# A change to a kernel

A Trainium2 kernel in raw Bass. Each change is traced through the code before it is run; then its result is given, and at the end why.

## The inputs

From the reference program:

~~~python
D_MODEL = 1024
BATCH = 1
SEQ = 512
DEPTH = 1
HG_HEADS = 8
HG_DK = 128
HG_DV = 128
HG_CHUNK = 64
RET_HEADS = 4
RET_DK = 256
RET_DV = 512
RET_CHUNK = 128
ROPE_BASE = 10000.0
PEER_HEADS = 8
PEER_NKEYS = 128
PEER_N_EXPERTS = PEER_NKEYS * PEER_NKEYS
PEER_QDIM = 256
PEER_HALF = PEER_QDIM // 2
PEER_TOPK = 16
PEER_BLOCK = 128
NORM_EPS = 1e-6
IN_SIZES = (HG_HEADS * HG_DK, HG_HEADS * HG_DK, HG_HEADS * HG_DV, HG_HEADS * HG_DV,
            RET_HEADS * RET_DK, RET_HEADS * RET_DK, RET_HEADS * RET_DV, RET_HEADS * RET_DV,
            D_MODEL, D_MODEL)
IN_WIDTH = (2 * HG_HEADS * HG_DK + 2 * HG_HEADS * HG_DV + 2 * RET_HEADS * RET_DK
            + 2 * RET_HEADS * RET_DV + 2 * D_MODEL)
CHUNK = 64
Q_BLOCK = 128
MIX = D_MODEL
W_LRU = MIX // 2
LRU_BLOCKS = 8
LRU_BW = W_LRU // LRU_BLOCKS
LRU_C = 8.0
CONV_A = 4
SB_HEADS = 4
SB_DH = MIX // 4 // SB_HEADS
SB_W = SB_HEADS * SB_DH
DF_HEADS = 4
DF_DV = MIX // 4 // DF_HEADS
DF_DQK = DF_DV // 2
CONV_FF = 3
def setup_inputs(seed=0):
    out = dict(first_inputs(seed))
    for name, value in second_inputs(seed + 1).items():
        if name != "x":
            out[name + "_2"] = value
    return out
def setup_inputs(seed=0):
    import zlib
    import numpy as np
    out = dict(_drawn_inputs(seed))
    spreads = {}
    factors = {'hg_norm_w': 3.133,
     'norm1_g_2': 3.236,
     'conv_a_b_2': 8.264,
     'b_rgate_2': 35.489,
     'b_igate_2': 33.208,
     'lam_k1_2': 8.0,
     'subln_g_2': 28.252,
     'norm2_g_2': 11.278,
     'conv_ff_b_2': 23.251,
     'final_g_2': 22.973}
    for name, (base, spread) in spreads.items():
        noise = np.random.default_rng([zlib.crc32(name.encode()), seed]).standard_normal(out[name].shape)
        drawn = base * np.exp(spread * noise) if base else spread * noise
        out[name] = __import__('jax').numpy.asarray(drawn.astype(out[name].dtype))
    for name, factor in factors.items():
        out[name] = (out[name] * factor).astype(out[name].dtype)
    return out
~~~

## The kernel

This version passes the check below. Parts that the changes do not touch are left out, as marked.

~~~python
import numpy as np
import concourse.bass as bass
from concourse import mybir
F32 = mybir.dt.float32
F32R = mybir.dt.float32r
U32 = mybir.dt.uint32
ACT = mybir.ActivationFunctionType
ALU = mybir.AluOpType
AX = mybir.AxisListType
P = 128
D = 1024
T = 512
KT = D // P
TT = T // P
EPS = 1e-6
HG_HEADS, HG_DK = 8, 128
RET_HEADS, RET_DK, RET_DV = 4, 256, 512
# ... lines 18 to 27 stand in the diff
FF = 2816
FF_TILES = FF // P
LAM_INIT = 0.8 - 0.6 * float(np.exp(-0.3 * 0))
LEVELS = [0, 64, 32, 16, 8, 4, 2, 1]
VEC = {}
_at = 0
for _name, _n in (("norm_mix", 8), ("bounds", 16), ("hg_norm", 8), ("norm_ffn", 8), ("final", 8),
# ... lines 35 to 40 left out
TAB = {}
# ... lines 42 to 51 left out
RAW = 4
class Count:
# ... lines 54 to 58 left out
    def due(self, sem, n=1, back=0):
        self.base[sem.name] = self.base.get(sem.name, 0) + n
        value = least = self.base[sem.name] - back
        for reg, deltas, first in self.loops:
            step = deltas.get(sem.name, 0)
            if step:
                value = value + reg * step
                least += step * first
        assert least >= 0 or isinstance(value, int), sem.name
        return max(value, 0) if isinstance(value, int) else value
    def once(self, body, *args):
        before = dict(self.base)
# ... lines 71 to 81 left out
    def repeat(self, n, body):
        self.once(body, 0)
        if n > 1:
            self.loop(1, n, body)
def build(nc, x, weights, vectors, tables, keys, lru_gates, out):
    top = nc.sbuf_base + (-nc.sbuf_base) % 64
    limit = nc.sbuf_usable_end
    def place(name, shape, at, dtype=F32):
        size = int(np.prod(shape[1:])) * 4
        assert top + at + size <= limit, (name, top + at + size, limit)
        return nc.alloc_sbuf_tensor_at(name, shape, dtype, offset=top + at)
    KB = 1024
    w_raw = place("w_raw", [P, RAW, 1024], 0)
    w_hi = place("w_hi", [P, 2, 1024], 16 * KB, F32R)
    w_lo = place("w_lo", [P, 2, 1024], 24 * KB, F32R)
    h_hi = place("h_hi", [P, KT, T], 32 * KB, F32R)
    h_lo = place("h_lo", [P, KT, T], 48 * KB, F32R)
    X0 = 64 * KB
    resid = place("resid", [P, KT, T], X0)
    SMALL = 80 * KB
# ... lines 102 to 107 stand in the diff
    vec = place("vec", [P, N_VEC], SMALL + 10 * KB + 832)
    TAB0 = SMALL + 10 * KB + 832 + 4 * N_VEC + (-4 * N_VEC) % 64
    tab = place("tab", [P, TAB["cos"][0]], TAB0)
    A0 = TAB0 + 4 * TAB["cos"][0]
    A0 += -A0 % 32
    def v(name, i=0, n=1):
        return vec[:, VEC[name][0] + i:VEC[name][0] + i + n]
# ... lines 115 to 143 left out
    ga = place("gate_a", [P, 8, T], A0 + 16 * KB)
    gb = place("gate_b", [P, 8, T], A0 + 32 * KB)
    or_hi = place("o_ret_hi", [P, 16, T], W0, F32R)
    or_lo = [place("o_ret_lo0", [P, 8, T], X0, F32R), place("o_ret_lo1", [P, 8, T], A0, F32R)]
# ... lines 148 to 154 stand in the diff
    S1 = A0 + 96 * KB
    top_s = place("top_s", [P, 16, TOPK], S1)
    top_u = place("top_u", [P, 16, TOPK], S1 + KB, U32)
    top_f = place("top_f", [P, 16, TOPK], S1 + 2 * KB)
    best_s = place("best_s", [P, PEER_HEADS, TOPK], S1 + 3 * KB)
    best_u = place("best_u", [P, CHOICES], S1 + 3 * KB + 512, U32)
    row_u = place("row_u", [P, 2, CHOICES], S1 + KB, U32)
    row_f = place("row_f", [P, 2, CHOICES], S1 + 4 * KB)
# ... lines 163 to 169 stand in the diff
    in2 = place("in2", [P, 16, T], A0)
    val2 = place("val2", [P, TT, 512], A0 + 32 * KB)
    mix_hi = place("mix_hi", [P, 8, T], A0 + 40 * KB, F32R)
    mix_lo = place("mix_lo", [P, 8, T], A0 + 56 * KB, F32R)
    B0 = A0 + 72 * KB
# ... lines 175 to 190 left out
    final = place("final", [P, KT, T], A0)
    bank = [nc.alloc_psum_tensor(f"bank{n}", [P, T], F32) for n in range(8)]
    gates = nc.dram_tensor("gates", (T // STAGED_TOKENS, NKEYS, NKEYS, STAGED_TOKENS), F32, kind="Internal").ap()
    def sem(name):
        return nc.alloc_semaphore(name)
# ... lines 196 to 201 left out
    distance_in, gates_out, out_done = (sem(n) for n in (
        "distance_in", "gates_out", "out_done"))
    hi_split, split_done, hot_gated = (sem(n) for n in (
        "hi_split", "split_done", "hot_gated"))
    tile_done, pair_used, sq_used, lev_done, far_done, o_done = (sem(n) for n in (
        "tile_done", "pair_used", "sq_used", "lev_done", "far_done", "o_done"))
    ret_s_done, ret_o_done, score_done, turned, batch_done, lru_gate_done = (sem(n) for n in (
# ... lines 209 to 211 left out
    acc_read_act, acc_read_dve, tok_read = (sem(n) for n in (
        "acc_read_act", "acc_read_dve", "tok_read"))
    act_step, sq_done, root_done, bounds_exp, logf_done, head_ready = (sem(n) for n in (
        "act_step", "sq_done", "root_done", "bounds_exp", "logf_done", "head_ready"))
    far_q_exp, lev_exp, att_far, o_read, rvh_ready, ret_o_read = (sem(n) for n in (
        "far_q_exp", "lev_exp", "att_far", "o_read", "rvh_ready", "ret_o_read"))
    score_read, scores_copied, best_exp, gate_read, ew_hi_ready, lam_exp = (sem(n) for n in (
        "score_read", "scores_copied", "best_exp", "gate_read", "ew_hi_ready", "lam_exp"))
    lam_ready, lru_gate_read, lru_decays, lru_root, lru_gelu, sb_ln = (sem(n) for n in (
        "lam_ready", "lru_gate_read", "lru_decays", "lru_root", "lru_gelu", "sb_ln"))
    sb_exp, df_exp, df_pt_read, df_o_read = (sem(n) for n in (
        "sb_exp", "df_exp", "df_pt_read", "df_o_read"))
    dve_step, eps_set, ones_set, h_ready, bounds_shifted, f_done = (sem(n) for n in (
# ... lines 225 to 230 stand in the diff
        "hot_ready", "weighted", "ew_ready", "x_added", "resid_ready", "lam_abs"))
    softplus_done, conv_done, lru_var, mixed_ready, sb_z_read, sb_sp_ready = (sem(n) for n in (
        "softplus_done", "conv_done", "lru_var", "mixed_ready", "sb_z_read", "sb_sp_ready"))
    sb_tail_read, sb_w_ready, sb_o_read, df_s_read, df_max, df_p_ready = (sem(n) for n in (
        "sb_tail_read", "sb_w_ready", "sb_o_read", "df_s_read", "df_max", "df_p_ready"))
    ff_silu, ff_ready, down_read, final_done = (sem(n) for n in (
        "ff_silu", "ff_ready", "down_read", "final_done"))
    START, at = {}, 0
    for name, n in STREAM:
        START[name] = at
        at += n
    START["end"] = at
    ACT_READ, at = {}, 0
# ... lines 244 to 249 left out
    def f32(t):
        return t.bitcast(F32)
# ... lines 252 to 254 left out
    def _(sp):
# ... lines 256 to 264 left out
        def load_run(first, n):
            def four(i):
# ... lines 267 to 290 left out
        def group(g):
            first = START["experts"] + g * (2 * GROUP)
            def four(i):
# ... lines 294 to 297 left out
            def four_values(i):
                for s in range(RAW):
                    load(first + GROUP + i * RAW + s, s)
            c.repeat(GROUP // RAW, four_values)
        c.once(group, 1)
        c.loop(2, NKEYS // GROUP, group)
        rest = N_STREAM - START["in_2"]
# ... lines 305 to 313 stand in the diff
        one_col = ones[:, 0:1]
        pool.wait_ge(ones_set, c.due(ones_set))
        def split(slot):
            pair = slot % 2
            pool.wait_ge(raw_loaded[slot], c.due(raw_loaded[slot], 16))
            pool.wait_ge(tile_done, c.due(tile_done, 1, back=2))
            nc.gpsimd.tensor_tensor(w_hi[:, pair, :], w_raw[:, slot, :], one_col.to_broadcast((P, 1024)), ALU.mult).then_inc(hi_split, 1)
            pool.wait_ge(hi_split, c.due(hi_split))
            nc.gpsimd.tensor_tensor(w_lo[:, pair, :], w_raw[:, slot, :], f32(w_hi[:, pair, :]), ALU.subtract).then_inc(split_done, 1)
            pool.wait_ge(split_done, c.due(split_done))
        def four(i):
            for s in range(RAW):
# ... lines 326 to 344 stand in the diff
    @block.tensor
    def _(pe):
        c = Count(pe, pe_passed)
        mm = nc.tensor.matmul
        def settle():
            pe.wait_ge(acc_read_act, c.due(acc_read_act, 0))
            pe.wait_ge(acc_read_dve, c.due(acc_read_dve, 0))
            pe.wait_ge(tok_read, c.due(tok_read, 0))
        def three(out_, hi, lo, rhs_hi, rhs_lo, first, last):
            mm(out_, hi, rhs_hi, start=first, stop=False)
            mm(out_, hi, rhs_lo, start=False, stop=False)
            return mm(out_, lo, rhs_hi, start=False, stop=last)
        def tile_fm(p, rhs_hi, rhs_lo, acc, first=True, last=True):
            pe.wait_ge(split_done, c.due(split_done))
            for k in range(KT):
                col = slice(k * P, (k + 1) * P)
                ins = three(acc, w_hi[:, p, col], w_lo[:, p, col], rhs_hi[:, k, :], rhs_lo[:, k, :],
                            first and k == 0, last and k == KT - 1)
            ins.then_inc(tile_done, 1)
        def tiles_fm(n, rhs_hi, rhs_lo, read):
            def two(i):
                for p in range(2):
                    pe.wait_ge(read, c.due(read, 1, back=2))
                    tile_fm(p, rhs_hi, rhs_lo, bank[p][:])
            c.repeat(n // 2, two)
# ... lines 370 to 375 stand in the diff
                pe.wait_ge(split_done, c.due(split_done))
                for k2 in range(2):
                    k = 2 * j + k2
                    col = slice(k2 * 512, k2 * 512 + 512)
                    for tt in range(TT):
                        tok = slice(tt * P, tt * P + P)
                        o = bank[2 + tt][:]
                        mm(o, h_hi[:, k, tok], w_hi[:, j % 2, col], start=k == 0, stop=False)
                        mm(o, h_hi[:, k, tok], w_lo[:, j % 2, col], start=False, stop=False)
                        ins = mm(o, h_lo[:, k, tok], w_hi[:, j % 2, col], start=False, stop=k == KT - 1)
                ins.then_inc(tile_done, 1)
        def dense_tm(groups):
            settle()
# ... lines 389 to 400 stand in the diff
            if part == 0:
                pe.wait_ge(acc_read_act, c.due(acc_read_act, 1, back=2))
                pe.wait_ge(split_done, c.due(split_done))
            for k in (2 * part, 2 * part + 1):
                col = slice(k * P, (k + 1) * P)
                ins = three(acc, w_hi[:, p, col], w_lo[:, p, col], h_hi[:, k, :], h_lo[:, k, :], k == 0, k == KT - 1)
            if part == 3:
                ins.then_inc(tile_done, 1)
        def hgrn_head(i, p):
            def level(lhs, rhs, l):
                pe.wait_ge(lev_read, c.due(lev_read, 1, back=2))
                for j in range(TT):
                    tok = slice(j * P, j * P + P)
                    ins = mm(bank[2 + l % 2][:, tok], lhs[:, tok], rhs[:, tok], start=j == 0, stop=j == TT - 1)
# ... lines 415 to 430 left out
            for j in range(TT):
                ins = mm(bank[6][:, j * P:T], head_v[p][:, j, :], att[:, j * 640:j * 640 + T - j * P], start=j == 0, stop=j == TT - 1)
# ... lines 433 to 445 left out
        def ret_head(i):
            pe.wait_ge(rot_ready, c.due(rot_ready))
            for j in range(TT):
                pe.wait_ge(ret_att, c.due(ret_att, 1, back=2))
                for k in range(2):
                    ins = mm(bank[2 + j % 2][:, 0:T - j * P], rot_k[:, k, j * P:j * P + P], rot_q[:, k, j * P:T],
# ... lines 452 to 456 left out
            for m in range(4):
                pe.wait_ge(ret_o_read, c.due(ret_o_read, 1, back=2))
                for j in range(TT):
                    ins = mm(bank[4 + m % 2][:, j * P:T], rvh[:, j, m * P:m * P + P], ratt[:, j * 512:j * 512 + T - j * P],
                             start=j == 0, stop=j == TT - 1)
                ins.then_inc(ret_o_done, 1)
            for m in range(4):
# ... lines 464 to 466 left out
                mm(bank[6][:], ones[:], sq[:, m % 2, :], start=m == 0, stop=m == 3).then_inc(sq_used, 1)
# ... lines 468 to 472 left out
        dense_fm(16, h_hi, h_lo, acc_read_act)
        pe.wait_ge(gated, c.due(gated, 16))
        settle()
        def two_deep(i):
            for n in range(2):
                pe.wait_ge(acc_read_dve, c.due(acc_read_dve, 1, back=2))
# ... lines 479 to 489 stand in the diff
            pe.wait_ge(score_read, c.due(score_read, 4, back=4))
            for n in range(16):
                ins = mm(bank[2 + n // 4][:, n % 4 * P:n % 4 * P + P], peer_q[:, n, tt * P:tt * P + P], sub_keys[:, n, :],
                         start=n % 4 == 0, stop=n % 4 == 3)
            ins.then_inc(score_done, 1)
        pe.wait_ge(score_read, c.due(score_read, 0))
        def turn():
            pe.wait_ge(chosen_done, c.due(chosen_done))
            for n in range(3):
# ... lines 499 to 515 stand in the diff
            gate_lot()
        tiles_fm(GROUP - sum(FIRST_KEYS), h_hi, h_lo, acc_read_act)
        pe.wait_ge(gate_read, c.due(gate_read, 0))
        def expert_values():
            for half in range(2):
                banks = [bank[(2 + half * 4 + m) % 8] for m in range(4)]
                pe.wait_ge(x_added, c.due(x_added, 4, back=8))
                pe.wait_ge(acc_read_act, c.due(acc_read_act, 0))
                def values(i, first, last):
                    for p in range(2):
                        pe.wait_ge(split_done, c.due(split_done))
                        for e in range(2):
                            pe.wait_ge(ew_ready, c.due(ew_ready))
                            for m in range(4):
                                col = slice(e * 512 + m * P, e * 512 + m * P + P)
                                ins = three(banks[m][:], w_hi[:, p, col], w_lo[:, p, col], ew_hi[:, e, :], ew_lo[:, e, :],
                                            first and p == 0 and e == 0, last and p == 1 and e == 1)
                            ins.then_inc(pair_used if e == 0 else tile_done, 1)
# ... lines 534 to 538 left out
        def group(g):
            pe.wait_ge(x_added, c.due(x_added, 0))
            dense_fm(GROUP, h_hi, h_lo, acc_read_act)
            expert_values()
        c.once(group, 1)
        c.loop(2, NKEYS // GROUP, group)
# ... lines 545 to 552 stand in the diff
            pe.wait_ge(lru_gate_read, c.due(lru_gate_read, 2, back=2))
            mm(bank[6][:], lru_w[:, n, :], lru[n % 2][:], start=True, stop=True)
            mm(bank[7][:], lru_w[:, 4 + n, :], lru[n % 2][:], start=True, stop=True).then_inc(lru_gate_done, 1)
            tiles_fm(2, h_hi, h_lo, acc_read_act)
        dense_tm(1)
        settle()
# ... lines 559 to 568 left out
        def sb_tails(h):
            pe.wait_ge(sb_sp_ready, c.due(sb_sp_ready, TT))
            for j in range(TT):
                pe.wait_ge(sb_tail_read, c.due(sb_tail_read, 1, back=2))
                acc = bank[j % 2]
                for j2 in range(j, TT):
                    ins = mm(acc[:, (j2 - j) * P:T - j * P], t_("later") if j2 == j else ones[:], sbw[:, j2, 0:T - j2 * P],
                             start=j2 == j, stop=j2 == TT - 1)
                ins.then_inc(sb_tail_done, 1)
        def sb_out(h):
# ... lines 579 to 581 left out
            for j in range(TT):
                ins = mm(bank[6][head_row(h), j * P:T], val2[:, j, h * 64:h * 64 + 64], sbw[:, j, 0:T - j * P],
# ... lines 584 to 591 left out
        def df_turn(h, i):
            pe.wait_ge(df_p_ready, c.due(df_p_ready))
            pe.wait_ge(df_pt_read, c.due(df_pt_read, 1, back=1))
            for j in range(i + 1):
                ins = nc.tensor.transpose(bank[4][:, j * P:j * P + P], dfp[:, j * P:j * P + P], t_("identity"))
            ins.then_inc(df_pt_done, 1)
        def df_out(h):
# ... lines 599 to 601 left out
            for j in range(TT):
                ins = mm(bank[7][head_row(h), j * P:T], val2[:, j, 256 + h * 64:256 + h * 64 + 64], dfpt[:, j, j * P:T],
# ... lines 604 to 608 left out
        for h in range(SB_HEADS):
# ... lines 610 to 618 left out
            df_logits(h, 3)
            df_turn(h, 2)
            sb_out(h)
# ... lines 622 to 632 stand in the diff
            for p in range(2):
                pe.wait_ge(split_done, c.due(split_done))
                for n in range(KT):
                    col = slice(n * P, n * P + P)
                    ins = three(bank[n][:], w_hi[:, p, col], w_lo[:, p, col], one(ff_hi, i * 2 + p), one(ff_lo, i * 2 + p),
                                first and p == 0, last and p == 1)
                ins.then_inc(tile_done, 1)
# ... lines 640 to 646 left out
    def _(act):
        c = Count(act, act_passed)
        fn = nc.scalar.activation
        def fn_at(*args, **kw):
            c.alone()
            return fn(*args, **kw)
        def evac(n, where, func=ACT.Copy, scale=1.0, first=0):
            def two(i):
                for p in range(2):
                    act.wait_ge(tile_done, c.due(tile_done))
                    fn_at(one(where, i * 2 + (first + p)), bank[p][:], func, scale=scale).then_inc(acc_read_act, 1)
            c.repeat(n // 2, two)
        def evac_tm(groups, where):
            def group(g):
                act.wait_ge(tile_done, c.due(tile_done, 4))
                for tt in range(TT):
# ... lines 663 to 679 stand in the diff
        evac(8, hk, ACT.Sigmoid)
        evac(8, hq_, ACT.Copy, HG_DK ** -0.5)
        evac_tm(2, hv)
        act.wait_ge(f_done, c.due(f_done))
        fn(hb[:], hb[:], ACT.Ln).then_inc(logf_done, 1)
        act.wait_ge(logf_done, c.due(logf_done))
        act.wait_ge(decay_done, c.due(decay_done, HG_HEADS))
        def head_copies(i, p):
            fn_at(head_k[p][:], one(hk, i), ACT.Copy).then_inc(head_ready, 1)
            fn_at(head_v[p][:], hv[:, :, bass.ds(i * 128, 128)], ACT.Copy).then_inc(head_ready, 1)
# ... lines 690 to 768 left out
        def silu(n):
            def two(i):
                for p in range(2):
                    act.wait_ge(tile_done, c.due(tile_done))
                    act.wait_ge(gated, c.due(gated, 1, back=2))
                    fn(sq[:, p, :], bank[p][:], ACT.Silu).then_inc(acc_read_act, 1)
            c.repeat(n // 2, two)
        silu(8)
        act.wait_ge(tile_done, c.due(tile_done, 8))
        silu(16)
        act.wait_ge(gated, c.due(gated, 0))
# ... lines 780 to 788 stand in the diff
            for n in range(4):
                fn(scores[:, tt, n * 4:n * 4 + 4, :].rearrange("p a n -> p (a n)"), bank[2 + n][:], ACT.Copy).then_inc(score_read, 1)
        def shares():
            act.wait_ge(best_shifted, c.due(best_shifted))
# ... lines 793 to 817 stand in the diff
        def expert_values():
            for half in range(2):
                def values(i):
                    if half == 0:
                        act.wait_ge(weighted, c.due(weighted, 4))
                    for p in range(2):
                        for e in range(2):
                            if e == 0:
                                act.wait_ge(pair_used, c.due(pair_used, 1, back=1))
                            else:
                                act.wait_ge(tile_done, c.due(tile_done, 1, back=1))
                            fn_at(ew_hi[:, e, :], one(expert_w, i * 4 + p * 2 + e), ACT.Copy).then_inc(ew_hi_ready, 1)
                c.repeat(GROUP // 4, values)
            act.wait_ge(ew_ready, c.due(ew_ready, 2 * GROUP))
        expert_values()
        def group(g):
            evac(GROUP, expert_w, ACT.Gelu_apprx_tanh)
            expert_values()
        c.once(group, 1)
        c.loop(2, NKEYS // GROUP, group)
# ... lines 838 to 847 stand in the diff
        act.wait_ge(softplus_done, c.due(softplus_done))
        fn(tiny[:, 58:60], tiny[:, 56:58], ACT.Exp).then_inc(lam_ready, 1)
        act.wait_ge(lam_ready, c.due(lam_ready))
        evac(8, in2)
        act.wait_ge(acc_read_act, ACT_READ["in_2"] + 8)
        for n in range(LRU_TILES):
            fn(in2[:, 4 + n, :], in2[:, 4 + n, :], ACT.Gelu_apprx_tanh).then_inc(lru_gelu, 1)
        for n in range(LRU_TILES):
            act.wait_ge(mixed_ready, c.due(mixed_ready, 1, back=1))
            act.wait_ge(lru_gate_done, c.due(lru_gate_done))
            fn(lru[2][:], bank[6][:], ACT.Sigmoid, bias=v("b_r", n)).then_inc(lru_gate_read, 1)
# ... lines 859 to 904 left out
        for h in range(SB_HEADS):
# ... lines 906 to 915 left out
            df_turned(1)
            df_exps(3)
            df_turned(2)
# ... lines 919 to 934 stand in the diff
        ve = nc.vector
        tt_ = ve.tensor_tensor
        ts = ve.tensor_scalar
        stt = ve.scalar_tensor_tensor
        def pair(hi, lo, value, done):
            ve.tensor_copy(hi, value).then_inc(dve_step, 1)
            dve.wait_ge(dve_step, c.due(dve_step))
            tt_(lo, value, f32(hi), ALU.subtract).then_inc(done, 1)
            dve.wait_ge(done, c.due(done))
        def inverse_root():
            dve.wait_ge(root_done, c.due(root_done))
            ve.reciprocal(rstd[:], rstd[:]).then_inc(dve_step, 1)
# ... lines 947 to 956 stand in the diff
        dve.wait_ge(ones_set, c.due(ones_set))
        dve.wait_ge(consts_in, c.due(consts_in, 32))
        b0, b1 = v("bounds", 0, 8), v("bounds", 8, 8)
        tt_(tiny[:, 16:24], b0, b1, ALU.max).then_inc(dve_step, 1)
        dve.wait_ge(dve_step, c.due(dve_step))
        tt_(tiny[:, 0:8], b0, tiny[:, 16:24], ALU.subtract).then_inc(dve_step, 1)
        dve.wait_ge(dve_step, c.due(dve_step))
        tt_(tiny[:, 8:16], b1, tiny[:, 16:24], ALU.subtract).then_inc(bounds_shifted, 1)
# ... lines 965 to 1138 left out
        def to_residual(n):
            def two(i):
                for p in range(2):
                    dve.wait_ge(tile_done, c.due(tile_done))
                    r = one(resid, i * 2 + p)
                    tt_(r, r, bank[p][:], ALU.add).then_inc(acc_read_dve, 1)
                    dve.wait_ge(acc_read_dve, c.due(acc_read_dve))
# ... lines 1146 to 1149 left out
        def best16(rows):
# ... lines 1151 to 1159 left out
            for values, top, index in rows:
                ve.max(top[:, 8:16], values).then_inc(dve_step, 1)
            dve.wait_ge(dve_step, c.due(dve_step, len(rows)))
            for values, top, index in rows:
                ve.max_index(index[:, 8:16], top[:, 8:16], values).then_inc(dve_step, 1)
            dve.wait_ge(dve_step, c.due(dve_step, len(rows)))
        def choose_halves(tt):
            dve.wait_ge(score_read, c.due(score_read, 4))
            best16([(scores[:, tt, n, :], top_s[:, n, :], top_u[:, n, :]) for n in range(16)])
            ve.tensor_copy(top_f[:], top_u[:]).then_inc(dve_step, 1)
# ... lines 1170 to 1177 stand in the diff
            ts(row_u[:, 0, :], best_u[:], 4, None, ALU.logical_shift_right).then_inc(dve_step, 1)
            ts(row_u[:, 1, :], best_u[:], 15, None, ALU.bitwise_and).then_inc(dve_step, 1)
            dve.wait_ge(dve_step, c.due(dve_step, 3))
            tt_(best_s[:], best_s[:], denom[:, 0, :].unsqueeze(2).to_broadcast((P, PEER_HEADS, TOPK)), ALU.subtract).then_inc(best_shifted, 1)
            ve.tensor_copy(row_f[:], row_u[:]).then_inc(dve_step, 1)
# ... lines 1183 to 1216 stand in the diff
            tt = lot // LOTS
            if lot % LOTS == 0:
                dve.wait_ge(turned, c.due(turned))
                if tt:
                    dve.wait_ge(hot_gated, c.due(hot_gated, P // TOKENS_PER_BATCH))
                else:
                    dve.wait_ge(score_read, c.due(score_read, 0) + 4 * (TT - 1))
                ve.tensor_copy(chosen_t[:], bank[6][:, 0:3 * P].rearrange("p (a n) -> p a n", n=P)).then_inc(dve_step, 1)
# ... lines 1225 to 1232 left out
        c.base[tile_done.name] = START["experts"]
# ... lines 1234 to 1257 left out
        def group(g):
            c.repeat(GROUP // 4, weigh)
            dve.wait_ge(weighted, c.due(weighted, GROUP))
            dve.wait_ge(tile_done, c.due(tile_done, GROUP))
            for half in range(2):
                c.repeat(GROUP // 4, low_parts)
                add_values(half)
        c.once(group, 1)
        c.loop(2, NKEYS // GROUP, group)
        dve.wait_ge(x_added, c.due(x_added, 8 * (NKEYS // GROUP)))
# ... lines 1268 to 1274 stand in the diff
        dve.wait_ge(dve_step, c.due(dve_step))
        tt_(z, z, lam, ALU.min).then_inc(lam_abs, 1)
        dve.wait_ge(lam_abs, c.due(lam_abs))
        dve.wait_ge(lam_exp, c.due(lam_exp))
        ts(z2, u, 2.0, None, ALU.add).then_inc(dve_step, 1)
        dve.wait_ge(dve_step, c.due(dve_step))
        ve.reciprocal(z2, z2).then_inc(dve_step, 1)
# ... lines 1282 to 1436 left out
        def ff(i):
            for p in range(2):
# ... lines 1439 to 1445 left out
                ts(y, acc[:], w[2], b, ALU.mult, ALU.add).then_inc(dve_step, 1)
                dve.wait_ge(dve_step, c.due(dve_step))
                stt(y[:, 1:T], acc[:, 0:T - 1], w[1], y[:, 1:T], ALU.mult, ALU.add).then_inc(dve_step, 1)
                dve.wait_ge(dve_step, c.due(dve_step))
                stt(y[:, 2:T], acc[:, 0:T - 2], w[0], y[:, 2:T], ALU.mult, ALU.add).then_inc(acc_read_dve, 1)
                dve.wait_ge(acc_read_dve, c.due(acc_read_dve))
            dve.wait_ge(ff_silu, c.due(ff_silu, 0))
            tt_(tmp[:, 0, :], act_g[:, 0, :], conv[:, 1, :], ALU.mult).then_inc(dve_step, 1)
            dve.wait_ge(dve_step, c.due(dve_step))
            pair(one(ff_hi, i), one(ff_lo, i), tmp[:, 0, :], ff_ready)
        c.repeat(FF_TILES, ff)
# ... lines 1457 to 1467 stand in the diff
    tab = np.zeros((P, N_TAB), f)
    def put(name, value):
        tab[:, TAB[name][0]:TAB[name][0] + TAB[name][1]] = value
# ... lines 1471 to 1496 left out
def kernel(**inputs):
# ... lines 1498 to 1510 left out
    at = np.cumsum([0, 1024, 1024, 1024, 1024, 1024, 1024, 2048, 2048, 1024, 1024])
    hq, hf, hi, hg, rq, rk, rv, rg, gate_a, gate_b = (w_in[:, at[n]:at[n + 1]] for n in range(10))
    w2 = a["w_in_2"][0]
    at = np.cumsum([0, 512, 512, 256, 256, 256, 256, 256, 256])
    xa, ya, sq, sk, sv, dq, dk, dv = (w2[:, at[n]:at[n + 1]] for n in range(8))
# ... lines 1516 to 1518 left out
    experts = np.concatenate([u_tiles, v_tiles], axis=1).reshape(-1, P, 1024)
# ... lines 1520 to 1536 left out
        np.broadcast_to(lam_qk, (P, 128))], axis=1)
# ... lines 1538 to 1558 left out
~~~

## The check

Each version is built for the chip and then run in the instruction-level simulator with its race detector on. The run must end, and the outputs must be finite and agree with the reference within bounds. A version can fail by a data race, a semaphore race, a deadlock, NaN or inf, wrong values, a read of memory that it has not written, or a refusal by the build. The simulator fills memory that was never written with NaN and refuses most reads of bytes that still belong to an earlier tile.

## Change 1, to the kernel above

~~~diff
--- before.py
+++ after.py
@@ -18,10 +18,12 @@
 PEER_HEADS, TOPK, NKEYS = 8, 16, 128
 CHOICES = PEER_HEADS * TOPK
 GROUP = 32
-FIRST_KEYS = (8, 4, 4, 4, 0, 4)
-TOKENS_PER_BATCH = 8
+FIRST_KEYS = (10, 2, 6, 2, 4, 0, 4, 0)
+TOKENS_PER_BATCH = 4
+HOTS = 4
 STAGED_TOKENS = 64
 LOTS = P // STAGED_TOKENS
+LOT_BATCHES = STAGED_TOKENS // TOKENS_PER_BATCH
 LRU_TILES = 4
 SB_HEADS, SB_DH = 4, 64
 DF_HEADS, DF_DV, DF_DQK = 4, 64, 32
@@ -102,6 +104,7 @@
     rstd = place("rstd", [P, T], SMALL)
     sq = place("sq", [P, 2, T], SMALL + 2 * KB)
     tmp = place("tmp", [P, 2, T], SMALL + 6 * KB)
+    normed_x = place("normed_x", [P, 4, T], SMALL + 2 * KB)
     ones = place("ones", [P, P], SMALL + 10 * KB)
     eps = place("eps", [P, 1], SMALL + 10 * KB + 512)
     tiny = place("tiny", [P, 64], SMALL + 10 * KB + 576)
@@ -148,7 +151,7 @@
     expert_w = place("expert_w", [P, GROUP, T], A0)
     scores = place("scores", [P, TT, 16, NKEYS], A0 + 24 * KB)
     sub_keys = place("sub_keys", [P, 16, NKEYS], A0 + 56 * KB)
-    hot1 = place("hot1", [P, 2, TOKENS_PER_BATCH, NKEYS], A0 + 56 * KB)
+    hot1 = place("hot1", [P, HOTS, TOKENS_PER_BATCH, NKEYS], A0 + 56 * KB)
     peer_q = place("peer_q", [P, 16, T], A0 + 64 * KB)
     stage = place("gate_stage", [P, NKEYS, STAGED_TOKENS], A0 + 64 * KB)
     cand = place("cand", [P, PEER_HEADS, TOPK * TOPK], SMALL + 2 * KB)
@@ -163,7 +166,7 @@
     chosen = place("chosen", [P, 3, CHOICES], S1 + 5 * KB)
     denom = place("denom", [P, 2, PEER_HEADS], S1 + 6 * KB + 512)
     chosen_t = place("chosen_t", [P, 3, P], S1 + 6 * KB + 576)
-    hot2 = place("hot2", [P, 2, TOKENS_PER_BATCH, NKEYS], S1 + 8 * KB + 64)
+    hot2 = place("hot2", [P, HOTS, TOKENS_PER_BATCH, NKEYS], S1 + 8 * KB + 64)
     g_in = place("gates_in", [P, 4, T], A0 + 64 * KB)
     ew_hi = place("ew_hi", [P, 2, T], A0 + 72 * KB, F32R)
     ew_lo = place("ew_lo", [P, 2, T], A0 + 76 * KB, F32R)
@@ -225,6 +228,8 @@
         "dve_step", "eps_set", "ones_set", "h_ready", "bounds_shifted", "f_done"))
     decay_done, far_e_ready, lev_diff, far_ready, lev_ready, lev_read = (sem(n) for n in (
         "decay_done", "far_e_ready", "lev_diff", "far_ready", "lev_ready", "lev_read"))
+    halves_done, norm_scaled = sem("halves_done"), sem("norm_scaled")
+    norm_hi = sem("norm_hi")
     rot_ready, ret_att, normed, gated, chosen_done, best_shifted = (sem(n) for n in (
         "rot_ready", "ret_att", "normed", "gated", "chosen_done", "best_shifted"))
     hot_ready, weighted, ew_ready, x_added, resid_ready, lam_abs = (sem(n) for n in (
@@ -305,9 +310,10 @@
         load_run(START["in_2"], rest - rest % RAW)
         for s in range(rest % RAW):
             load(N_STREAM - rest % RAW + s, s)
-        sp.wait_ge(final_done, c.due(final_done, KT))
-        sp.dma_start(out, final[:]).then_inc(out_done, 16)
-        sp.wait_ge(out_done, 16)
+        for k in range(0, KT, 2):
+            sp.wait_ge(final_done, c.due(final_done, 2))
+            sp.dma_start(out[:, k:k + 2, :], final[:, k:k + 2, :]).then_inc(out_done, 16)
+        sp.wait_ge(out_done, 16 * KT // 2)
     @block.gpsimd
     def _(pool):
         c = Count(pool, pool_passed)
@@ -326,19 +332,22 @@
                 split(s)
         c.repeat(START["experts"] // RAW, four)
         def gate_lot(lot):
-            def two(i):
-                for p in range(2):
+            def batches(i):
+                for p in range(HOTS):
                     pool.wait_ge(hot_ready, c.due(hot_ready, 2))
-                    at = bass.ds((lot % LOTS) * STAGED_TOKENS + (i * 2 + p) * TOKENS_PER_BATCH, TOKENS_PER_BATCH)
+                    at = bass.ds((lot % LOTS) * STAGED_TOKENS + (i * HOTS + p) * TOKENS_PER_BATCH, TOKENS_PER_BATCH)
                     gate = chosen_t[:, 2, at]
                     nc.gpsimd.tensor_tensor(hot1[:, p], hot1[:, p], gate.unsqueeze(2).to_broadcast((P, TOKENS_PER_BATCH, NKEYS)),
                                             ALU.mult).then_inc(hot_gated, 1)
-            c.repeat(STAGED_TOKENS // TOKENS_PER_BATCH // 2, two)
+            c.repeat(LOT_BATCHES // HOTS, batches)
+        tile = START["experts"]
         for lot in range(TT * LOTS):
-            if lot < len(FIRST_KEYS) and FIRST_KEYS[lot]:
-                c.repeat(FIRST_KEYS[lot] // RAW, four)
+            for n in range(FIRST_KEYS[lot]):
+                split((tile + n) % RAW)
+            tile += FIRST_KEYS[lot]
             gate_lot(lot)
         rest = N_STREAM - START["experts"] - sum(FIRST_KEYS)
+        assert tile % RAW == 0
         c.repeat(rest // RAW, four)
         for s in range(rest % RAW):
             split(s)
@@ -370,6 +379,33 @@
         def dense_fm(n, rhs_hi, rhs_lo, read):
             settle()
             tiles_fm(n, rhs_hi, rhs_lo, read)
+        def first_two(rhs_hi, rhs_lo, read, ready):
+            settle()
+            pe.wait_ge(read, c.due(read, 2, back=2))
+            pe.wait_ge(split_done, c.due(split_done, 2))
+            for k in range(KT):
+                ready(k)
+                col = slice(k * P, (k + 1) * P)
+                for p in range(2):
+                    ins = three(bank[p][:], w_hi[:, p, col], w_lo[:, p, col], rhs_hi[:, k, :], rhs_lo[:, k, :], k == 0, k == KT - 1)
+                    if k == KT - 1:
+                        ins.then_inc(tile_done, 1)
+        def h_part(k):
+            pe.wait_ge(h_ready, c.due(h_ready))
+        def fresh_fm(n, read):
+            first_two(h_hi, h_lo, read, h_part)
+            tiles_fm(n - 2, h_hi, h_lo, read)
+        def square_sum(k):
+            pe.wait_ge(sq_done, c.due(sq_done))
+            mm(bank[7][:], ones[:], sq[:, k % 2, :], start=k == 0, stop=k == KT - 1).then_inc(sq_used, 1)
+        def residual_fm(rhs_hi, rhs_lo, ready):
+            first_two(rhs_hi, rhs_lo, acc_read_dve, ready)
+            for n in range(2, KT):
+                pe.wait_ge(acc_read_dve, c.due(acc_read_dve, 1, back=2))
+                tile_fm(n % 2, rhs_hi, rhs_lo, bank[n % 2][:])
+                square_sum(n - 2)
+            square_sum(KT - 2)
+            square_sum(KT - 1)
         def group_tm():
             pe.wait_ge(tok_read, c.due(tok_read, TT, back=TT))
             for j in range(4):
@@ -389,12 +425,10 @@
             c.repeat(groups, lambda g: group_tm())
         def norm():
             for k in range(KT):
-                pe.wait_ge(sq_done, c.due(sq_done))
-                mm(bank[7][:], ones[:], sq[:, k % 2, :], start=k == 0, stop=k == KT - 1).then_inc(sq_used, 1)
+                square_sum(k)
         pe.wait_ge(ones_set, c.due(ones_set))
         norm()
-        pe.wait_ge(h_ready, c.due(h_ready, KT))
-        dense_fm(16, h_hi, h_lo, acc_read_act)
+        fresh_fm(16, acc_read_act)
         dense_tm(2)
         settle()
         def tile_part(p, acc, part):
@@ -479,11 +513,8 @@
                 tile_fm(0, or_hi[:, 0:8, :], or_lo[0], bank[n][:], last=False)
                 tile_fm(1, or_hi[:, 8:16, :], or_lo[1], bank[n][:], first=False)
         c.repeat(4, two_deep)
-        pe.wait_ge(h_ready, c.due(h_ready, KT))
-        dense_fm(8, h_hi, h_lo, acc_read_dve)
-        norm()
-        pe.wait_ge(h_ready, c.due(h_ready, KT))
-        dense_fm(16, h_hi, h_lo, acc_read_act)
+        residual_fm(h_hi, h_lo, h_part)
+        fresh_fm(16, acc_read_act)
         settle()
         pe.wait_ge(keys_in, c.due(keys_in, 16))
         for tt in range(TT):
@@ -499,17 +530,17 @@
                 ins = nc.tensor.transpose(bank[6][:, n * P:n * P + P], chosen[:, n, :], t_("identity"))
             ins.then_inc(turned, 1)
         def gate_lot():
-            def two(i):
-                for p in range(2):
+            def batches(i):
+                for p in range(HOTS):
                     pe.wait_ge(hot_gated, c.due(hot_gated))
-                    pe.wait_ge(gate_read, c.due(gate_read, 2, back=4))
+                    pe.wait_ge(gate_read, c.due(gate_read, 1, back=HOTS))
                     for t in range(TOKENS_PER_BATCH):
-                        ins = mm(bank[2 + 2 * p + t // 4][:, t % 4 * P:t % 4 * P + P], hot2[:, p, t, :], hot1[:, p, t, :],
-                                 start=t % 4 == 0, stop=t % 4 == 3)
+                        ins = mm(bank[2 + p][:, t * P:t * P + P], hot2[:, p, t, :], hot1[:, p, t, :],
+                                 start=t == 0, stop=t == TOKENS_PER_BATCH - 1)
                     ins.then_inc(batch_done, 1)
-            c.repeat(STAGED_TOKENS // TOKENS_PER_BATCH // 2, two)
+            c.repeat(LOT_BATCHES // HOTS, batches)
         for lot in range(TT * LOTS):
-            if lot < len(FIRST_KEYS) and FIRST_KEYS[lot]:
+            if FIRST_KEYS[lot]:
                 tiles_fm(FIRST_KEYS[lot], h_hi, h_lo, acc_read_act)
             if lot % LOTS == 0:
                 turn()
@@ -545,8 +576,7 @@
         pe.wait_ge(x_added, c.due(x_added, 0))
         norm()
         norm()
-        pe.wait_ge(h_ready, c.due(h_ready, KT))
-        dense_fm(8, h_hi, h_lo, acc_read_act)
+        fresh_fm(8, acc_read_act)
         pe.wait_ge(lru_in, c.due(lru_in, 16))
         for n in range(LRU_TILES):
             pe.wait_ge(conv_done, c.due(conv_done))
@@ -622,11 +652,13 @@
             df_turn(h, 3)
             df_out(h)
         df_squares(1)
-        pe.wait_ge(mixed_ready, c.due(mixed_ready, 6))
-        dense_fm(8, mix_hi, mix_lo, acc_read_dve)
-        norm()
-        pe.wait_ge(h_ready, c.due(h_ready, KT))
-        dense_fm(2 * FF_TILES, h_hi, h_lo, acc_read_dve)
+        def mixed_part(k):
+            if k in (4, 5):
+                pe.wait_ge(sb_o_read, c.due(sb_o_read, 0) - 1 + (k - 4))
+            else:
+                pe.wait_ge(mixed_ready, c.due(mixed_ready))
+        residual_fm(mix_hi, mix_lo, mixed_part)
+        fresh_fm(2 * FF_TILES, acc_read_dve)
         settle()
         pe.wait_ge(ff_ready, c.due(ff_ready, FF_TILES))
         def down(i, first, last):
@@ -663,17 +695,22 @@
                     fn_at(where[:, tt, bass.ds(g * 512, 512)], bank[2 + tt][:], ACT.Copy).then_inc(tok_read, 1)
                     act.wait_ge(tok_read, c.due(tok_read))
             c.repeat(groups, group)
-        def norm(src, width=D):
+        def norm(each=None):
             for k in range(KT):
+                if each:
+                    act.wait_ge(each, c.due(each))
                 act.wait_ge(sq_used, c.due(sq_used, 1, back=2))
-                fn(sq[:, k % 2, :], src[:, k, :], ACT.Square).then_inc(sq_done, 1)
-                act.wait_ge(sq_done, c.due(sq_done))
+                fn(sq[:, k % 2, :], resid[:, k, :], ACT.Square).then_inc(sq_done, 1)
             act.wait_ge(sq_used, c.due(sq_used, 0))
             fn(rstd[:], bank[7][:], ACT.Sqrt, scale=1.0 / D, bias=eps[:]).then_inc(root_done, 1)
-            act.wait_ge(root_done, c.due(root_done))
+        def norm_parts():
+            for k in range(KT):
+                act.wait_ge(norm_scaled, c.due(norm_scaled))
+                fn(h_hi[:, k, :], normed_x[:, k % 4, :], ACT.Copy).then_inc(norm_hi, 1)
         act.wait_ge(x_in, c.due(x_in, 16))
         act.wait_ge(eps_set, c.due(eps_set))
-        norm(resid)
+        norm()
+        norm_parts()
         act.wait_ge(bounds_shifted, c.due(bounds_shifted))
         fn(tiny[:, 0:16], tiny[:, 0:16], ACT.Exp).then_inc(bounds_exp, 1)
         act.wait_ge(bounds_exp, c.due(bounds_exp))
@@ -780,9 +817,10 @@
         act.dma_start(sub_keys[:], keys).then_inc(keys_in, 16)
         act.wait_ge(tile_done, c.due(tile_done, 16))
         act.dma_start(resid[:], x).then_inc(x_in, 16)
+        act.wait_ge(acc_read_dve, c.due(acc_read_dve, 16))
+        norm(acc_read_dve)
         act.wait_ge(tile_done, c.due(tile_done, 8))
-        act.wait_ge(acc_read_dve, c.due(acc_read_dve, 24))
-        norm(resid)
+        norm_parts()
         evac(16, peer_q)
         for tt in range(TT):
             act.wait_ge(score_done, c.due(score_done))
@@ -793,25 +831,30 @@
             fn(best_s[:], best_s[:], ACT.Exp).then_inc(best_exp, 1)
         def staged(lot):
             act.wait_ge(gates_out, c.due(gates_out, 16, back=16))
-            def two(i):
-                for p in range(2):
+            def batches(i):
+                for p in range(HOTS):
                     act.wait_ge(batch_done, c.due(batch_done))
-                    for b in range(2):
-                        t0 = i * (2 * TOKENS_PER_BATCH) + p * TOKENS_PER_BATCH + 4 * b
-                        fn_at(stage[:, :, bass.ds(t0, 4)].rearrange("p k t -> p t k"),
-                              bank[2 + 2 * p + b][:].rearrange("p (t k) -> p t k", k=NKEYS), ACT.Copy).then_inc(gate_read, 1)
-            c.repeat(STAGED_TOKENS // TOKENS_PER_BATCH // 2, two)
-            act.wait_ge(gate_read, c.due(gate_read, 2 * STAGED_TOKENS // TOKENS_PER_BATCH))
+                    t0 = (i * HOTS + p) * TOKENS_PER_BATCH
+                    fn_at(stage[:, :, bass.ds(t0, TOKENS_PER_BATCH)].rearrange("p k t -> p t k"),
+                          bank[2 + p][:].rearrange("p (t k) -> p t k", k=NKEYS), ACT.Copy).then_inc(gate_read, 1)
+            c.repeat(LOT_BATCHES // HOTS, batches)
+            act.wait_ge(gate_read, c.due(gate_read, LOT_BATCHES))
             act.dma_start(gates[lot:lot + 1, :, :, :].rearrange("b k a t -> k (b a t)"),
                           stage[:].rearrange("p a t -> p (a t)")).then_inc(gates_out, 16)
         tile = 0
         for lot in range(TT * LOTS):
-            if lot < len(FIRST_KEYS) and FIRST_KEYS[lot]:
-                evac(FIRST_KEYS[lot], expert_w, ACT.Gelu_apprx_tanh, first=tile)
-                tile += FIRST_KEYS[lot]
+            first = FIRST_KEYS[lot] // 2 if lot == 0 else FIRST_KEYS[lot]
+            first -= first % 2
             if lot % LOTS == 0:
+                act.wait_ge(halves_done, c.due(halves_done))
+            for n in ((first, FIRST_KEYS[lot] - first) if lot == 0 else (FIRST_KEYS[lot],)):
+                if n:
+                    evac(n, expert_w, ACT.Gelu_apprx_tanh, first=tile)
+                tile += n
+                if lot == 0 and n == first:
+                    shares()
+            if lot and lot % LOTS == 0:
                 shares()
-                act.wait_ge(chosen_done, c.due(chosen_done))
             staged(lot)
         evac(GROUP - tile, expert_w, ACT.Gelu_apprx_tanh, first=tile)
         act.wait_ge(gates_out, c.due(gates_out, 0))
@@ -838,10 +881,10 @@
         act.wait_ge(tile_done, c.due(tile_done, 0))
         act.dma_start(lru_w[:], lru_gates).then_inc(lru_in, 16)
         act.dma_start(distance[:], tables[:, TAB["distance"][0]:TAB["distance"][0] + T]).then_inc(distance_in, 16)
-        act.wait_ge(x_added, c.due(x_added, 8 * (NKEYS // GROUP)))
-        norm(resid)
-        act.wait_ge(resid_ready, c.due(resid_ready, KT))
-        norm(resid)
+        act.wait_ge(x_added, c.due(x_added, KT * (NKEYS // GROUP - 1)))
+        norm(x_added)
+        norm(resid_ready)
+        norm_parts()
         act.wait_ge(lam_abs, c.due(lam_abs))
         fn(tiny[:, 0:4], tiny[:, 4:8], ACT.Exp).then_inc(lam_exp, 1)
         act.wait_ge(lam_exp, c.due(lam_exp))
@@ -919,16 +962,15 @@
             df_turned(3)
         df_squares(1)
         df_root()
-        act.wait_ge(acc_read_dve, c.due(acc_read_dve, 8))
-        norm(resid)
+        norm(acc_read_dve)
+        norm_parts()
         def ff(i):
             act.wait_ge(acc_read_dve, c.due(acc_read_dve, 2))
             act.wait_ge(ff_ready, c.due(ff_ready, 1, back=1))
             fn(act_g[:, 0, :], conv[:, 0, :], ACT.Silu).then_inc(ff_silu, 1)
             act.wait_ge(ff_silu, c.due(ff_silu))
         c.repeat(FF_TILES, ff)
-        act.wait_ge(down_read, c.due(down_read, KT))
-        norm(resid)
+        norm(down_read)
     @block.vector
     def _(dve):
         c = Count(dve, dve_passed)
@@ -947,10 +989,18 @@
             dve.wait_ge(dve_step, c.due(dve_step))
         def normed_pair(gain):
             inverse_root()
+            def scale(k):
+                stt(normed_x[:, k % 4, :], resid[:, k, :], v(gain, k), rstd[:], ALU.mult, ALU.mult).then_inc(norm_scaled, 1)
+            for k in range(3):
+                scale(k)
             for k in range(KT):
-                stt(tmp[:, k % 2, :], resid[:, k, :], v(gain, k), rstd[:], ALU.mult, ALU.mult).then_inc(dve_step, 1)
-                dve.wait_ge(dve_step, c.due(dve_step))
-                pair(h_hi[:, k, :], h_lo[:, k, :], tmp[:, k % 2, :], h_ready)
+                dve.wait_ge(norm_hi, c.due(norm_hi))
+                tt_(h_lo[:, k, :], normed_x[:, k % 4, :], f32(h_hi[:, k, :]), ALU.subtract).then_inc(h_ready, 1)
+                if k + 3 < KT:
+                    if k:
+                        dve.wait_ge(h_ready, c.due(h_ready))
+                    scale(k + 3)
+            dve.wait_ge(h_ready, c.due(h_ready, 4))
         ve.memset(eps[:], EPS).then_inc(eps_set, 1)
         dve.wait_ge(eps_set, c.due(eps_set))
         ve.memset(ones[:], 1.0).then_inc(ones_set, 1)
@@ -1170,8 +1220,9 @@
             by_half = top_s[:].rearrange("p (h two) r -> p two h r", two=2)
             shape = (P, PEER_HEADS, TOPK, TOPK)
             tt_(cand[:].rearrange("p h (a b) -> p h a b", b=TOPK), by_half[:, 0].unsqueeze(3).to_broadcast(shape),
-                by_half[:, 1].unsqueeze(2).to_broadcast(shape), ALU.add).then_inc(dve_step, 1)
-            dve.wait_ge(dve_step, c.due(dve_step, 2))
+                by_half[:, 1].unsqueeze(2).to_broadcast(shape), ALU.add).then_inc(halves_done, 1)
+            dve.wait_ge(dve_step, c.due(dve_step))
+            dve.wait_ge(halves_done, c.due(halves_done))
         def choose(tt):
             best16([(cand[:, h, :], best_s[:, h, :], best_u[:, h * TOPK:h * TOPK + TOPK]) for h in range(PEER_HEADS)])
             ve.tensor_copy(denom[:, 0, :], best_s[:, :, 0]).then_inc(dve_step, 1)
@@ -1183,34 +1234,34 @@
             dve.wait_ge(dve_step, c.due(dve_step))
             keys_by_half = top_f[:].rearrange("p (h two) r -> p two h r", two=2)
             shape = (P, PEER_HEADS, TOPK, TOPK)
-            pick = [scores[:, tt, :, :].rearrange("p a n -> p (a n)"), cand[:].rearrange("p h n -> p (h n)")]
+            pick = cand[:].rearrange("p h n -> p (h n)")
             for n in range(2):
-                tt_(pick[n].rearrange("p (c r) -> p c r", r=TOPK), row_f[:, n, :].unsqueeze(2).to_broadcast((P, CHOICES, TOPK)),
+                p3 = pick.rearrange("p (c r) -> p c r", r=TOPK)
+                p4 = pick.rearrange("p (h k r) -> p h k r", k=TOPK, r=TOPK)
+                tt_(p3, row_f[:, n, :].unsqueeze(2).to_broadcast((P, CHOICES, TOPK)),
                     t_("iota16").unsqueeze(1).to_broadcast((P, CHOICES, TOPK)), ALU.is_equal).then_inc(dve_step, 1)
-            dve.wait_ge(dve_step, c.due(dve_step, 2))
-            for n in range(2):
-                p4 = pick[n].rearrange("p (h k r) -> p h k r", k=TOPK, r=TOPK)
+                dve.wait_ge(dve_step, c.due(dve_step))
                 tt_(p4, p4, keys_by_half[:, n].unsqueeze(2).to_broadcast(shape), ALU.mult).then_inc(dve_step, 1)
-            dve.wait_ge(dve_step, c.due(dve_step, 2))
-            for n in range(2):
-                ve.tensor_reduce(chosen[:, n, :], pick[n].rearrange("p (c r) -> p c r", r=TOPK), AX.X, ALU.add).then_inc(dve_step, 1)
+                dve.wait_ge(dve_step, c.due(dve_step))
+                ve.tensor_reduce(chosen[:, n, :], p3, AX.X, ALU.add).then_inc(dve_step, 1)
+                dve.wait_ge(dve_step, c.due(dve_step))
             dve.wait_ge(best_exp, c.due(best_exp))
             ve.tensor_reduce(denom[:, 0, :], best_s[:], AX.X, ALU.add).then_inc(dve_step, 1)
-            dve.wait_ge(dve_step, c.due(dve_step, 3))
+            dve.wait_ge(dve_step, c.due(dve_step))
             ve.reciprocal(denom[:, 1, :], denom[:, 0, :]).then_inc(dve_step, 1)
             dve.wait_ge(dve_step, c.due(dve_step))
             tt_(chosen[:, 2, :].rearrange("p (h k) -> p h k", k=TOPK), best_s[:],
                 denom[:, 1, :].unsqueeze(2).to_broadcast((P, PEER_HEADS, TOPK)), ALU.mult).then_inc(chosen_done, 1)
         def one_hots(lot):
-            def two(i):
-                for p in range(2):
-                    dve.wait_ge(batch_done, c.due(batch_done, 1, back=2))
-                    at = bass.ds((lot % LOTS) * STAGED_TOKENS + (i * 2 + p) * TOKENS_PER_BATCH, TOKENS_PER_BATCH)
+            def batches(i):
+                for p in range(HOTS):
+                    dve.wait_ge(batch_done, c.due(batch_done, 1, back=HOTS))
+                    at = bass.ds((lot % LOTS) * STAGED_TOKENS + (i * HOTS + p) * TOKENS_PER_BATCH, TOKENS_PER_BATCH)
                     big = (P, TOKENS_PER_BATCH, NKEYS)
                     for key, hot in ((1, hot2), (0, hot1)):
                         tt_(hot[:, p], chosen_t[:, key, at].unsqueeze(2).to_broadcast(big),
                             t_("iota128").unsqueeze(1).to_broadcast(big), ALU.is_equal).then_inc(hot_ready, 1)
-            c.repeat(STAGED_TOKENS // TOKENS_PER_BATCH // 2, two)
+            c.repeat(LOT_BATCHES // HOTS, batches)
         choose_halves(0)
         choose(0)
         for lot in range(TT * LOTS):
@@ -1268,7 +1319,7 @@
         inverse_root()
         for k in range(KT):
             stt(resid[:, k, :], resid[:, k, :], v("final", k), rstd[:], ALU.mult, ALU.mult).then_inc(resid_ready, 1)
-            dve.wait_ge(resid_ready, c.due(resid_ready))
+        dve.wait_ge(resid_ready, c.due(resid_ready, KT))
         normed_pair("norm1")
         lam, u, z, z2, s = v("lam", 0, 4), tiny[:, 0:4], tiny[:, 4:8], tiny[:, 8:12], tiny[:, 12:16]
         ts(z, lam, -1.0, None, ALU.mult).then_inc(dve_step, 1)
@@ -1457,11 +1508,9 @@
         dve.wait_ge(tile_done, c.due(tile_done, FF_TILES))
         for n in range(KT):
             tt_(resid[:, n, :], resid[:, n, :], bank[n][:], ALU.add).then_inc(down_read, 1)
-            dve.wait_ge(down_read, c.due(down_read))
         inverse_root()
         for k in range(KT):
             stt(final[:, k, :], resid[:, k, :], v("final2", k), rstd[:], ALU.mult, ALU.mult).then_inc(final_done, 1)
-            dve.wait_ge(final_done, c.due(final_done))
     block.__exit__(None, None, None)
 def tables_of_shapes():
     f = np.float32
~~~

### Trace

1. Hunks in order.
- Constants: FIRST_KEYS becomes eight entries, TOKENS_PER_BATCH 4, HOTS 4, LOT_BATCHES 16.
- `normed_x` is a new 8 KiB buffer at SMALL+2K, over `sq` and `tmp`.
- `hot1` and `hot2` change shape.
- New semaphores: `halves_done`, `norm_scaled`, `norm_hi`.
- SP sends the output in four DMAs.
- Pool: batches of four tokens, and single splits per lot.
- PE: `first_two`, `fresh_fm`, `square_sum`, `residual_fm`, `mixed_part`; gate banks 2+p.
- ACT: `norm(each)`, `norm_parts`, one copy per batch, shares placed inside lot 0.
- DVE: `normed_pair` reworked, `choose` uses only `cand`, four-slot one-hots, several self-waits removed.

2. Sizes. `hot1` was 2·8·128·4 = 8 KiB and is 4·4·128·4 = 8 KiB; `hot2` is the same. `normed_x` ends at SMALL+10K, exactly where `ones` starts. No space grows.

3. `normed_pair` slots. scale(0..2) fill slots 0, 1, 2. At k=0 DVE waits norm_hi 1, subtracts, and scale(3) takes fresh slot 3. At k=1 the h_ready wait has value 1, so subtract 0 is complete, and norm_hi 2 covers ACT's copy 0; scale(4) reuses slot 0. At k=4, h_ready 4 covers subtract 3, and scale(7) reuses slot 3. The loop takes four h_ready waits and the closing `c.due(h_ready, 4)` reaches 8. The ring is sound.

4. Does scale(0) overwrite `sq` while PE reads it? ACT issues Sqrt only after `c.due(sq_used, 0)`, and DVE waits root_done. All eight ones-matmuls have finished. Closed by those two waits.

5. Removed waits in ACT `norm`. Square k writes sq[k%2] after sq_used reaches k−1 (1-based: square k+1 needs k−1 uses), which is behind PE's read and hence behind the previous write. Back-to-back norms share bank 7 and rstd: could PE restart bank 7 under the first Sqrt? The second norm's first square waits resid_ready 1, which follows `inverse_root`, hence root_done. The second Sqrt writes rstd only after all eight resid_ready. Both close.

6. `h_hi` is now written by ACT. After retention ACT waits `c.due(tile_done, 8)` before `norm_parts`. In the last block acc_read_dve reaches all eight tiles before Sqrt, and those tiles read mix_*; older h readers had their banks evacuated. PE's `h_part` waits h_ready k, which follows norm_hi k, so both halves are there.

7. `first_two`. The read wait has value base+2−2, and split_done base+2. Pool's second split needs only tile n−2, so both pairs can be ready. Banks 0 and 1 each get one start at k=0: the groups are in different banks, so one start clears nothing of the other. tile_done for p=0 fires while PE writes bank 1 only. `tiles_fm(n-2)` keeps parity: 14, 6 and 42 tiles.

8. `residual_fm` cycle? At n=2 PE runs tile 2, then waits sq_done 1; ACT square 0 needs acc_read_dve for tile 0, which DVE gives on tile_done 1. At n=7, square 5 needs tile 5. After the loop, squares 6 and 7 need tiles 6 and 7, already issued. ACT's count is 16 then 8 singles, 24 as before. No cycle.

9. `mixed_part`. mixed_ready is taken at k=0..3, 6, 7, giving 1..6 as before. For k=4,5 the value is the count already taken of sb_o_read, minus 1, then plus 0. The lines that produce it and PE's earlier dues are left out; bank 6 holds two heads per tile, so two increments and a count of 2 fit, giving waits of 1 and 2.

10. FIRST_KEYS sums to 10+2+6+2+4+0+4+0 = 28, leaving `tiles_fm(4)`; `repeat(0)` would still run once, but every zero is guarded on PE and ACT, and Pool's range(0) is empty. 28 is a multiple of RAW, so the assert holds if START["experts"] is, which the earlier `four` repeat already needs. Lot 0 on ACT: first = 5−1 = 4, so evac(4), shares, evac(6).

11. Does expert_w overwrite live scores? Tile j is at A0+2K·j; scores[tt] covers tiles 12+4tt..15+4tt. Lot 0 and 1 write tiles 0–11, below scores. Lot 2 writes 12–17 after halves_done 2, lot 3 writes 18–19 in scores[1], lot 4 writes 20–23 after halves_done 3, lot 6 writes 24–27 after 4. `choose` no longer touches scores, since `pick` is cand. The last evac writes 28–31 over hot1, after all batch_done waits in `staged`. Closed.

12. Deadlock in the lots? DVE choose(0) needs best_exp; ACT gives it after four tiles, which PE and Pool can deliver without DVE. PE finishes ten tiles once ACT evacuates four more, then `turn`. For lot 2, ACT waits halves_done 2 after staged(1). The place of `choose_halves(1)` in DVE's loop is left out, but neither it nor the scores it reads needs a tile of lot 2.

13. Gate batches. Batch b waits gate_read b−4 for bank 2+p, one_hots waits batch_done b−4, Pool waits hot_ready 2b. Sixteen batches per lot match ACT's `c.due(gate_read, LOT_BATCHES)`; DVE's hot_gated count is 128/4 = 32 per turn. Four 128-column products fill one bank with a single start.

14. `choose`. Each of the three cand steps is waited, so dve_step is fully counted before the denom reduce, whose due drops from 3 to 1. In `choose_halves` one increment moved to halves_done and the due dropped from 2 to 1. Consistent.

15. `norm(x_added)`: 24 then 25..32. PE still waits all of x_added before its norm, so bank 7 is free of the value sums.

16. `norm(down_read)`. Down sums fill banks 0..7, and DVE reads bank 7 at down_read 8. ACT can now signal sq_done 1 after down_read 1, and the ones-matmul starts in bank 7. Is PE held until down_read 8? Its lines after `down` are left out. The expert part has `pe.wait_ge(x_added, c.due(x_added, 0))` in the same place, but no printed line closes this one. It stays the open danger of a race.

17. Tail. resid reads by the final scaling follow root_done, which follows all down_read. SP waits final_done 2, 4, 6, 8 and then 64 = 4·16 on out_done, the full total, so sharing that semaphore is harmless under the Trainium skill's DMA rule that only the full count means landed.

18. Weighing. Every printed slot ring, count and bank closes. The riskiest new access that printed lines do close is expert_w over scores, by the halves_done wait. The one open place is bank 7 at the last norm, resting on unseen PE lines, and it would show as a data race. The forecast is a pass, with that as the main reservation.

Verdict before the run: it passes the check (chance of passing: 74 in 100).

### Result

The version passed the check.

## Why change 1 passed

A near version deadlocked:

~~~text
DeadlockException: Deadlock detected!
simulate(): machine quiescent with 10 timeline(s) still parked — deadlock:
  Core 0: PE waits for ACT, ACT waits for PE.
  The program has branches, so an instruction said to be still to come may never run.
  Core 0: PE is stuck at I-4134 (Matmult, kernel.py:400): sq_done (Sem147) is 32 and must be >= 33. ACT I-9550 (Activation, kernel.py:703) would add 1, but comes 2 instructions after I-9548, where ACT is stuck; 41 more instructions would add to it.
[cut]
~~~

From that version to this one:

~~~diff
--- before.py
+++ after.py
@@ -818,7 +818,7 @@
         act.wait_ge(tile_done, c.due(tile_done, 16))
         act.dma_start(resid[:], x).then_inc(x_in, 16)
-        act.wait_ge(tile_done, c.due(tile_done, 8))
         act.wait_ge(acc_read_dve, c.due(acc_read_dve, 16))
         norm(acc_read_dve)
+        act.wait_ge(tile_done, c.due(tile_done, 8))
         norm_parts()
         evac(16, peer_q)
~~~

`residual_fm` weaves the norm into the projection. After issuing tile 2, PE enters `square_sum(n - 2)` and blocks on `pe.wait_ge(sq_done, c.due(sq_done))`. ACT must therefore square residual tile 0 when only three of the eight tiles have been issued.

In this version ACT reaches `norm(acc_read_dve)` with waits for one tile at a time. `act.wait_ge(tile_done, c.due(tile_done, 8))` comes after it, so PE can issue tiles 3 to 7. `norm_parts()` then overwrites `h_hi`, the operand those eight tiles read. The moved wait stands before it, though `norm(acc_read_dve)` has by then already waited for DVE's read of all eight tiles, each of which follows that tile's `tile_done`. What decides the outcome is that the wait comes late enough to avoid the cycle.

The near version puts the same wait before `norm(acc_read_dve)`. ACT then needs eight `tile_done` increments before its first square, while PE needs that square before tile 3. The message shows the cycle: PE is stuck at I-4134 with `sq_done` at 32, needing 33, and ACT I-9550, which would add 1, lies behind I-9548, where ACT is stuck. The part of the message shown does not print the semaphore of I-9548. The position of the `tile_done` wait is all that differs, and moving it removes the deadlock.

The rule comes from the code and the message: each engine's stream issues in order, so a wait must not need work that its own later instructions release. Nothing here was run on a chip.

The trace in hindsight. The forecast was right. Step 8 decided it: it ran PE's tile 2 against ACT's square 0 and found no cycle. Step 6 placed `c.due(tile_done, 8)` before `norm_parts`. Neither step said that this wait must also stay behind `norm(acc_read_dve)`, and step 18 ranked `expert_w` over `scores` as the riskiest new access that printed lines do close, and bank 7 at the last norm as the one open place, instead.



Steps 9, 12 and 16 rested partly on left-out lines: the `sb_o_read` count, the place of `choose_halves(1)`, and PE's lines after `down`. The pass settles these for the simulator: no deadlock, and no race reported on bank 7. It does not show which line orders bank 7.

To carry over. When a producer's tile loop is interleaved with a consumer's reduction, compare each count the consumer waits for before its first reply with the number of tiles the producer can issue before it needs that reply, and check that a wait covering the whole loop, direct or through a third engine, still stands before the overwrite.
